# A change to a kernel

A Trainium2 kernel in raw Bass. Each change is traced through the code before it is run; then its result is given, and at the end why.

## The inputs

From the reference program:

~~~python
D_MODEL = 1024
BATCH = 1
SEQ = 512
DEPTH = 2
BLOCK = 128
A_HEADS = 8
A_HEAD_DIM = 64
A_WIDTH = A_HEADS * A_HEAD_DIM
DILATED = ((128, 1), (512, 4), (2048, 16))
B_WIDTH = D_MODEL - A_WIDTH
SCONV_WIDTH = 3
IN_SPLITS = (A_WIDTH, A_WIDTH, A_WIDTH, B_WIDTH, B_WIDTH, B_WIDTH)
IN_WIDTH = sum(IN_SPLITS)
RET_HEADS = 4
RET_KDIM = D_MODEL // RET_HEADS
RET_VDIM = 2 * D_MODEL // RET_HEADS
RET_CHUNK = 128
ROPE_BASE = 10000.0
D_FF = 2816
FFN_CONV_WIDTH = 3
EPS = 1e-6
N_EVEN = (DEPTH + 1) // 2
N_ODD = DEPTH // 2
HEAD_DIM = 64
NSA_HEADS = 8
NSA_KV_HEADS = 2
NSA_GROUP = NSA_HEADS // NSA_KV_HEADS
SB_HEADS = 8
CMP_BLOCK = 32
CMP_STRIDE = 16
SLC_BLOCK = 64
SLC_TOPK = 16
WINDOW = 512
WIN_QBLOCK = 128
SLC_QCHUNK = 64
SB_QBLOCK = 128
CONV_WIDTH = 3
ROPE_THETA = 10000.0
RMS_EPS = 1e-6
NEG_INF = -1e30
FORCE_BONUS = 1e4
NSA_WIDTH = NSA_HEADS * HEAD_DIM
KV_WIDTH = NSA_KV_HEADS * HEAD_DIM
SB_WIDTH = SB_HEADS * HEAD_DIM
IN_WIDTH_2 = sum(IN_SPLITS_2)
def setup_inputs(seed=0):
    out = dict(first_inputs(seed))
    for name, value in second_inputs(seed + 1).items():
        if name != "x":
            out[name + "_2"] = value
    return out
def setup_inputs(seed=0):
    import zlib
    import numpy as np
    out = dict(_drawn_inputs(seed))
    spreads = {}
    factors = {'even_q_gain': 8.0,
     'even_k_gain': 8.0,
     'ret_gn_gain': 5.057,
     'g_pre_mix_2': 2.805,
     'ck_pe_2': 8.0,
     'ck_b1_2': 26.536,
     'cv_pe_2': 8.0,
     'cv_b1_2': 35.29,
     'g_post_mix_2': 3.507,
     'g_pre_ffn_2': 3.097,
     'conv_b_2': 5.909,
     'g_post_ffn_2': 4.352}
    for name, (base, spread) in spreads.items():
        noise = np.random.default_rng([zlib.crc32(name.encode()), seed]).standard_normal(out[name].shape)
        drawn = base * np.exp(spread * noise) if base else spread * noise
        out[name] = jnp.asarray(drawn.astype(out[name].dtype))
    for name, factor in factors.items():
        out[name] = (out[name] * factor).astype(out[name].dtype)
    return out
~~~

## The kernel

This version passes the check below. Parts that the changes do not touch are left out, as marked.

~~~python
import math
from collections import namedtuple
from contextlib import ExitStack
import numpy as np
import concourse.bass as bass
from concourse import mybir
F32 = mybir.dt.float32
F32R = mybir.dt.float32r
I32 = mybir.dt.int32
ALU = mybir.AluOpType
ACT = mybir.ActivationFunctionType
AX = mybir.AxisListType
S = 512
NQ = 4
DT = 8
# ... lines 16 to 41 left out
        self.handle, self.count, self.at = handle, 0, {}
    def tell(self, *events, by=1):
        self.count += by
        for event in events:
            assert self.at.setdefault(event, self.count) == self.count, event
        return self.handle
# ... lines 48 to 50 left out
    def wait_ge(self, flag, event):
        if self.engine is None:
            return
        v = flag.at[event]
        if self.seen.get(id(flag), 0) < v:
            self.seen[id(flag)] = v
            self.engine.wait_ge(flag.handle, v)
# ... lines 58 to 60 left out
class Weights:
    def __init__(self):
        self.units, self.pieces, self.first, self.final, self.raws = [], [], {}, {}, {}
    def unit(self, src, width, piece):
        u = len(self.units)
        self.units.append((src, width, range(len(self.pieces), len(self.pieces) + width // piece if piece else len(self.pieces))))
        if piece:
            self.pieces += [(u, c, piece) for c in range(0, width, piece)]
    def stationary(self, src, u, keys, nk):
        base = len(self.pieces)
        for i in range(len(keys) * nk // 8):
            self.unit(src[u + i], UNIT, HALF)
        for i, k in enumerate(keys):
            self.first[k], self.final[k] = base + i * nk // 4, base + ((i + 1) * nk - 1) // 4
        return u + len(keys) * nk // 8
    def moving(self, src, u, key, n, per):
        self.first[key] = len(self.pieces)
        for k in range(0, DT, per):
            self.unit(src[u + k // per][:, 0:min(per, DT - k) * n], min(per, DT - k) * n, n)
        self.final[key] = len(self.pieces) - 1
    def raw(self, src, key):
        self.raws[key] = len(self.units)
        self.unit(src, UNIT, 0)
    def ahead(self, key):
        return min([self.final[key] + 3] + [self.final["n", l, 7] for l in range(2) if key[:2] == ("n", l)])
def weights(D):
    W = Weights()
# ... lines 88 to 95 stand in the diff
        W.stationary(D[f"w_up{f}"], u, [("up", f, i) for i in range(5, 2 * FT)], DT)
        W.stationary(D[f"w_down{f}"], 0, [("down", f, j) for j in range(DT)], FT)
    ffn(0)
    u = W.stationary(D["w_ret"], 0, [("r", "g")], 32)
    W.moving(D["w_ret_v"], 0, ("rv", 0), 512, 2)
    for h in range(4):
        u = W.stationary(D["w_ret"], u, [("rg", h, m) for m in range(4)], DT)
        if h < 3:
            u = W.stationary(D["w_ret"], u, [("rqk", h + 1, i) for i in range(4)], DT)
            W.moving(D["w_ret_v"], 4 * (h + 1), ("rv", h + 1), 512, 2)
    u = W.stationary(D["w_ret_out"], 0, [("ro", "g")], 48)
    W.stationary(D["w_ret_out"], u, [("ro", j) for j in range(3, DT)], 16)
    ffn(1)
    for l in range(2):
        u = W.stationary(D[f"w_in{l}"], 0, [("n", l, "g")], 40)
        u = W.stationary(D[f"w_in{l}"], u, [("n", l, j) for j in range(5, 8)], DT)
        for i in range(4):
            W.raw(D[f"w1_{l}"][i], ("w1", l, i))
        W.moving(D[f"w_tm{l}"], 0, ("tm", l), 280, 3)
        u = W.stationary(D[f"w_in{l}"], u, [("sb", l, j) for j in range(8)], DT)
        W.moving(D[f"w_sbv{l}"], 0, ("sbv", l), 512, 2)
        W.stationary(D[f"w_in{l}"], u, [("gm", l, j) for j in range(16)], DT)
        W.stationary(D[f"w_proj{l}"], 0, [("y", l, i) for i in range(16)], 4)
        W.stationary(D[f"w_out{l}"], 0, [("wo", l, j) for j in range(DT)], DT)
# ... lines 120 to 122 left out
class Kit:
    def wh(self, p, a, w):
        return self.WH[:, p % SPLIT * HALF + a:p % SPLIT * HALF + a + w]
    def wl(self, p, a, w):
        return self.WL[:, p % SPLIT * HALF + a:p % SPLIT * HALF + a + w]
    def raw(self, p):
        u, c, w = self.W.pieces[p]
        return self.RB[:, u % RING * UNIT + c:u % RING * UNIT + c + w]
    def slot(self, u):
        return self.RB[:, u % RING * UNIT:(u % RING + 1) * UNIT]
    def landed(self, u):
        return (self.F.land0, self.F.land1, self.F.land2, self.F.land3)[u % RING]
# ... lines 135 to 146 left out
    def den(self, t, u, a, n=1):
        at = 128 + 16 * (t % 2) + 4 * a + u
        return self.SM[:, at:at + n]
    def big(self, at, n=S):
        return self.BIG[:, at:at + n]
    def bigr(self, at, n=S):
        return self.BIGR[:, at:at + n]
    def cs(self, name, n=128):
        return self.C[:, CST[name]:CST[name] + n]
    def vec(self, name, i=0):
        return self.VC[:, VEC[name] + i:VEC[name] + i + 1]
    def up(self, i):
        return self.big((2 * FT - 1 - i) * S) if i < 10 else self.tmp(2 * i % 5)
# ... lines 160 to 165 left out
def bc(ap, dims):
    return bass.AP(ap.tensor, ap.offset, [list(ap.ap[0])] + [list(d) for d in dims])
def memory(nc, ctx):
    K = Kit()
    def sb(name, n, dt=F32):
        return ctx.enter_context(nc.sbuf_tensor(name, [128, n], dt))
    K.X = sb("x", DT * S)
    at = nc.sbuf_base
    K.XH = sb("xh", DT * S, F32R)
    K.XM = nc.alloc_sbuf_tensor_at("xm", [128, DT * S], F32, offset=at)
    K.XL = sb("xl", DT * S, F32R)
    K.RB = sb("ring", RING * UNIT)
    K.WH = sb("wh", SPLIT * HALF, F32R)
    K.WL = sb("wl", SPLIT * HALF, F32R)
# ... lines 180 to 186 stand in the diff
    K.ROPE = sb("rope", 2 * S)
    K.RSB = sb("rs", S)
    K.C = sb("cst", NCST)
    K.SM = sb("sm", 256)
    K.VC = sb("vec", NVEC)
    K.BK = [ctx.enter_context(nc.psum_tensor(f"bank{i}", [128, 512], F32)) for i in range(8)]
    K.F = Flags(*[Flag(ctx.enter_context(nc.semaphore(f"s_{name}"))) for name in FLAGS])
    K.place = {}
    B, BR, PP = K.BIG, K.BIGR, K.PP
# ... lines 196 to 202 stand in the diff
    K.RQ = [K.big(16384 + j * S) for j in range(4)]
    K.RV = B[:, 18432:20480]
    K.WT = [K.big(20480 + j * S) for j in range(4)]
    K.cosr, K.sinr = PP[:, 2048:2560], PP[:, 2560:3072]
    K.NQT = [K.big(j * S) for j in range(4)]
    K.KSL, K.KWN, K.KC, K.VCB = K.big(2048), K.big(2560), K.big(3072, 544), K.big(3616, 544)
    K.kcr, K.vcr = (t.rearrange("p (n r) -> p n r", r=16) for t in (K.KC, K.VCB))
    K.TM = K.big(4160, 1120)
    K.tmq = K.TM.rearrange("p (q n) -> p q n", q=NQ)
    K.SBQ = [K.big(5280 + j * S) for j in range(4)]
    K.SBK = [K.big(7328 + j * S) for j in range(4)]
    K.SBV, K.CS = K.big(9376, 2048), K.big(19616, 1024)
    K.GM = [K.big(11424 + j * S) for j in range(16)]
    K.ropes = [K.KC[:, 16:528], *K.NQT, K.KSL, K.KWN]
    K.hid, K.gates = K.big(20640, 128), K.big(20896, 96)
    K.gv = K.gates.rearrange("p (q n) -> p q n", q=NQ)
    K.kcc, K.vcc = K.big(20992, 64), B[0:64, 21056:21184]
    off = {3: 0, 2: 128, 1: 384, 0: 768}
    K.SPB = [K.big(2048 + off[0]), K.big(3328 + off[0]), K.big(20640 + off[0]), K.CS[:, 0:512]]
    K.SPH = [{kt: K.bigr(o + off[kt], S - 128 * kt) for kt in (1, 2, 3)} for o in (2048, 3328, 20640)]
    K.SPH.append({1: K.bigr(20128, 384), 2: K.bigr(4608, 256), 3: K.bigr(20512, 128)})
    K.SPL = [{kt: K.TMPR[:, o + off[kt]:o + off[kt] + S - 128 * kt] for kt in (1, 2, 3)} for o in (0, 768, 1536)]
    K.SPL.append({1: K.bigr(21920, 384), 2: K.TMPR[:, 2304:2560], 3: K.bigr(22304, 128)})
    K.TN = K.bigr(4864, 256)
# ... lines 227 to 229 left out
def even_steps(K):
    out = []
    for j in range(4):
        for qts in ((3,), (2, 0), (1,)):
            pairs = []
            for qt, at in zip(qts, (0, 384)):
                pairs.append([Unit(K.Q[j], K.Q[4 + j], lambda kt, h=2 * j + i: K.VT[:, kt * S + h * 64:kt * S + (h + 1) * 64],
                                   K.DIL, 64 * i, qt, at, ("qk", j), ("qk", 4 + j), ("freed", "e", "v", 3), True, True, None,
                                   None) for i in range(2)])
            out.append(Step(pairs, None, None, ("on", "e", j) if qts == (1,) else None, K.Q[j]))
    return out
def nsa_steps(K, l):
    out = []
    for j in range(4):
        for m, parts in enumerate((((3, 1, 0),), ((3, 2, 0),), ((2, 1, 0), (0, 1, 384)), ((2, 2, 0), (0, 2, 384)),
                                   ((1, 1, 0), (1, 2, 256)))):
            pairs = []
            for qt, br, at in parts:
                pair = []
                for kv in range(2):
                    h, v0 = 4 * kv + j, (br - 1) * 128 + 64 * kv
                    pair.append(Unit(K.NQT[j], (K.KSL, K.KWN)[br - 1], lambda kt, v0=v0: K.TM[:, kt * 280 + v0:kt * 280 + v0 + 64],
                                     K.cs("causal", 512), 64 * kv, qt, at, ("rope", l, 1 + j), ("rope", l, 4 + br),
                                     ("freed", "tm", l, 3), False, br == 2, K.gv[:, qt, 3 * h + br:3 * h + br + 1],
                                     ("gates", l)))
                pairs.append(pair)
            early = 0 if j == 0 and m == 0 else j + 1 if m == 2 and j < 3 else None
            out.append(Step(pairs, early, j if m == 0 else None, ("on", l, j) if m == 4 else None, K.NQT[j]))
    return out
# ... lines 259 to 265 stand in the diff
        ("n", 0): ("g_pre_mix_2", 0), ("f", 2): ("g_pre_ffn_2", 0), ("n", 1): ("g_pre_mix_2", 8), ("f", 3): ("g_pre_ffn_2", 8)}
POOLED = (("f", 2), ("n", 1), ("f", 3))
FUNC = (ACT.Silu, ACT.Silu, ACT.Gelu_apprx_tanh, ACT.Gelu_apprx_tanh)
def taps(K, f, i):
    c = i // 2 + i % 2 * FT
# ... lines 271 to 277 left out
def build(nc, D, out):
    with ExitStack() as ctx:
        K = memory(nc, ctx)
        K.D, K.out, K.W = D, out, weights(D)
# ... lines 282 to 301 left out
def sync_program(e, q, K):
    F, W = K.F, K.W
    e.dma_start(K.x(0), K.D["x"][:, 0:S]).then_inc(F.x0.tell("x", by=16), 16)
    for u, (src, width, pieces) in enumerate(W.units):
        if u >= RING:
            before = W.units[u - RING][2]
            for p in before:
                q.wait_ge(F.hi, ("piece", p))
                q.wait_ge(F.lo, ("piece", p))
            if len(before) == 0:
                q.wait_ge(F.attn, ("unit", u - RING))
        if u == 0:
            e.dma_start(K.slot(u)[:, 0:HALF], src[:, 0:HALF]).then_inc(F.first.tell("first", by=16), 16)
            e.dma_start(K.slot(u)[:, HALF:width], src[:, HALF:width]).then_inc(K.landed(u).tell(("unit", u), by=16), 16)
        else:
            e.dma_start(K.slot(u)[:, 0:width], src).then_inc(K.landed(u).tell(("unit", u), by=16), 16)
        if u == RING - 1:
            e.dma_start(K.VC[:, 8:NVEC], K.D["vec"][:, 8:NVEC]).then_inc(F.vec.tell("vec", by=16), 16)
            e.dma_start(K.C[:, :], K.D["cst"]).then_inc(F.cst.tell("cst", by=16), 16)
            e.dma_start(K.POSI, bass.AP(K.D["pos"].tensor, 0, [[0, 128], [1, S]])).then_inc(F.pos.tell("pos", by=16), 16)
            e.dma_start(K.DIL, K.D["dil"]).then_inc(F.dil.tell("dil", by=16), 16)
# ... lines 323 to 329 left out
    q.wait_ge(F.proj, ("tile", "down", 3, DT - 1))
def tensor_program(e, q, K):
    F, W, BK = K.F, K.W, K.BK
    vacated = {}
    at = [-1, 0]
    turn = [[5, 6, 7], 0]
    def empty(b):
        for flag, event in vacated.get(b, ()):
            q.wait_ge(flag, event)
# ... lines 339 to 342 left out
    def take():
        if at[1] == 0:
            at[0] += 1
        p, c = at[0], at[1]
        at[1] = (at[1] + 1) % 4
        return p, c
    def high(o, p, c, oh, start):
        if c == 0:
            q.wait_ge(F.hi, ("piece", p))
        e.matmul(o, K.wh(p, c * 128, 128), oh, start=start, stop=False, skip_group_check=True)
        if c == 0:
            q.wait_ge(F.lo, ("piece", p))
        e.matmul(o, K.wl(p, c * 128, 128), oh, start=False, stop=False, skip_group_check=True)
    def low(o, p, c, ol, stop, *events):
# ... lines 357 to 359 left out
        if events:
            m.then_inc(F.proj.tell(*events), 1)
# ... lines 362 to 369 left out
    def steps(key, nk, operand, freed, b=None, hooks={}):
        b = next_bank() if b is None else b
        K.place[key] = b
# ... lines 373 to 383 left out
        vacated[b] = [(freed, ("freed", *key))]
# ... lines 385 to 403 left out
    def by_token(key, n, s, flag, hooks={}):
        for k in range(DT):
            at[0] += 1
            p = at[0]
            q.wait_ge(F.hi, ("piece", p))
            q.wait_ge(F.act, ("xh", s, k))
            q.wait_ge(F.dve, ("xl", s, k))
            for i in range(NQ):
                if k == 0:
                    empty(i)
                    vacated[i] = [(flag, ("freed", *key, i))]
                c = slice(k * S + i * 128, k * S + (i + 1) * 128)
                o = BK[i][:, 0:n]
                e.matmul(o, K.XH[:, c], K.wh(p, 0, n), start=k == 0, stop=False)
                e.matmul(o, K.XL[:, c], K.wh(p, 0, n), start=False, stop=False)
                if i == 0:
                    q.wait_ge(F.lo, ("piece", p))
                m = e.matmul(o, K.XH[:, c], K.wl(p, 0, n), start=False, stop=k == DT - 1)
                events = [("tile", *key, i)] if k == DT - 1 else []
                if i == NQ - 1:
                    events.append(("piece", p))
                if events:
                    m.then_inc(F.proj.tell(*events), 1)
            if k in hooks:
                hooks[k]()
    def sums(s, slot, b=2, apart=None):
        q.wait_ge(F.pool if s in POOLED else F.dve, ("sq", s))
        q.wait_ge(F.cst, "cst")
        empty(b)
        vacated[b] = [(F.dve, ("ms", s))]
# ... lines 434 to 445 left out
        vacated[b] = [(freed, event)]
# ... lines 447 to 450 left out
    def norm(s, first=1, second=3):
# ... lines 452 to 458 left out
    def fills(gens):
        gens = list(gens)
        def fill(n):
            while n > 0 and gens:
                try:
                    next(gens[0])
                    n -= 1
                except StopIteration:
                    gens.pop(0)
        return fill
    half = [None]
    def soft(L, steps, fill, upto):
        n = len(steps)
        for t in range(n + 3):
# ... lines 473 to 500 left out
            if 0 <= t - 3 < n:
# ... lines 502 to 509 left out
                for pair in step.pairs:
                    for kt in range(pair[0].qt + 1):
                        for i, u in enumerate(pair):
# ... lines 513 to 520 left out
    def cmp_turn(l, j):
# ... lines 522 to 524 left out
        empty(b)
        for i in range(NQ):
            c0 = (4 * j + i) * 64
            m = e.transpose(BK[b][0:64, i * 128:(i + 1) * 128], K.CS[:, c0:c0 + 64], K.cs("ident"))
        m.then_inc(F.attn.tell(("ct", l, j)), 1)
        vacated[b] = [(F.act, ("ct", l, j))]
# ... lines 531 to 533 left out
    tile(("e", 3), DT, xn(s), F.dve, norm(s, 2, 4))
    for j in range(3):
        square_sums(j)
    for j in range(4, 8):
        tile(("e", j), DT, xn(s), F.dve)
# ... lines 539 to 559 stand in the diff
        q.wait_ge(F.act, ("oh", "e", k))
        return K.bigr(8192 + k * S)
    def mixed_low(k):
        q.wait_ge(F.dve, ("ol", "e", k))
        return K.bigr(12288 + k * S)
# ... lines 565 to 567 left out
    def hidden(f):
        def oh(k):
            q.wait_ge(F.act, ("hh", f, k))
            return K.bigr(k * S)
        def ol(k):
            q.wait_ge(F.dve, ("hl", f, k))
            return K.bigr((FT + k) * S)
# ... lines 575 to 639 left out
    for l in range(2):
        s = ("n", l)
        def rotated(r):
# ... lines 643 to 645 left out
            e.matmul(BK[b][:, :], K.cs("rot"), K.tmp(2 * r % 4), start=True, stop=True).then_inc(F.attn.tell(("rot", l, r)), 1)
# ... lines 647 to 658 left out
        for i in range(2):
# ... lines 660 to 666 left out
            for part in range(2):
                u = W.raws["w1", l, 2 * i + part]
                q.wait_ge(K.landed(u), ("unit", u))
# ... lines 670 to 675 left out
                m.then_inc(F.attn.tell(("cmp", l, i, part), ("unit", u)), 1)
# ... lines 677 to 712 left out
        fill = fills(steps(("gm", l, j), DT, xn(s), F.dve) for j in range(16))
# ... lines 714 to 766 left out
        vacated[4] = [(F.act, half[0])]
# ... lines 768 to 782 left out
def scalar_program(e, q, K):
    F, W, BK = K.F, K.W, K.BK
    nxt = [0]
    def hi_to(p):
        while nxt[0] <= min(p, len(W.pieces) - 1):
            i = nxt[0]
            nxt[0] += 1
            u, c, w = W.pieces[i]
            if i == 0:
                q.wait_ge(F.first, "first")
            else:
                q.wait_ge(K.landed(u), ("unit", u))
            if i >= SPLIT:
                q.wait_ge(F.proj, ("piece", i - SPLIT))
            e.activation(K.wh(i, 0, w), K.raw(i), ACT.Copy, bias=0.0, scale=1.0).then_inc(F.hi.tell(("piece", i)), 1)
    def hi_for(key):
        hi_to(W.ahead(key))
    def prescale(s, j):
        e.activation(K.xh(j), K.x(j), ACT.Copy, bias=0.0, scale=K.vec(GAIN[s][0], GAIN[s][1] + j)).then_inc(
            F.act.tell(("xh", s, j)), 1)
    def square(s, j, src):
        e.activation(K.tmp(j % 3), src, ACT.Square, bias=0.0, scale=1.0).then_inc(F.act.tell(("sq", s, j)), 1)
    def rs_row(s):
        q.wait_ge(F.stat, ("spread", s))
        e.activation(K.RSB[:, :], BK[3][:, :], ACT.Copy, bias=0.0, scale=1.0).then_inc(F.act.tell(("rs", s)), 1)
# ... lines 808 to 820 left out
    def square_qk(j):
# ... lines 822 to 824 left out
        e.activation(K.tmp(j % 5), K.Q[j], ACT.Square, bias=0.0, scale=1.0).then_inc(F.act.tell(("qksq", j)), 1)
    def by_token(key, n, dst, s, accum=None, hooks={}):
        for k in range(DT):
            hi_to(W.first[key] + k + 3)
            if k in hooks:
                hooks[k]()
        q.wait_ge(F.pool, ("rsn", s))
        for i in range(NQ):
            q.wait_ge(F.proj, ("tile", *key, i))
            if accum is None:
                e.activation(dst(i), BK[i][:, 0:n], ACT.Copy, bias=0.0, scale=K.SM[:, 224 + i:225 + i]).then_inc(
                    F.act.tell(("freed", *key, i)), 1)
            else:
                e.activation(dst(i), BK[i][:, 0:n], ACT.Identity, bias=0.0, scale=K.SM[:, 224 + i:225 + i],
                             accum_out=accum[:, i:i + 1]).then_inc(F.act.tell(("freed", *key, i)), 1)
    def soft(L, steps, after):
        n = len(steps)
        for t in range(n + 3):
            if t < n:
                j = steps[t].early
                if j is not None:
# ... lines 846 to 848 left out
                    e.activation(K.cp(j)[0:64, :], K.bank(("ct", L[1], j))[0:64, :], ACT.Copy, bias=0.0, scale=1.0).then_inc(
# ... lines 850 to 857 left out
            if 0 <= t - 2 < n:
                for i in range(2):
# ... lines 860 to 863 left out
                    e.activation(K.pt(2 * (t - 2) + i)[:, 0:w], BK[2 + i][:, 0:w], ACT.Copy, bias=0.0, scale=1.0).then_inc(
                        F.act.tell(("pt", L, t - 2, i)), 1)
            if 0 <= t - 3 < n and steps[t - 3].done is not None:
                q.wait_ge(F.attn, ("values", L, t - 3))
                e.activation(steps[t - 3].out, BK[4][:, :], ACT.Copy, bias=0.0, scale=1.0).then_inc(
                    F.act.tell(steps[t - 3].done), 1)
    def split(s, srcs, j0):
        for j, (src, flag, event) in enumerate(srcs, j0):
            q.wait_ge(flag, event)
            e.activation(K.xh(j), src, ACT.Copy, bias=0.0, scale=1.0).then_inc(F.act.tell(("xh", s, j)), 1)
    s = ("e",)
    def first_tile(j):
# ... lines 876 to 880 left out
        if j == 0:
            hi_to(0)
        square(s, j, K.x(j))
    e.dma_start(K.VC[:, 0:8], K.D["vec"][:, 0:8]).then_inc(F.gain.tell("gain", by=16), 16)
    for i, (j0, j1) in enumerate(((1, 2), (2, 4), (4, 6), (6, 8))):
        e.dma_start(K.X[:, j0 * S:j1 * S], K.D["x"][:, j0 * S:j1 * S]).then_inc(
# ... lines 887 to 891 left out
    for j in range(3):
        square_qk(j)
    for j in range(3, 8):
        hi_for(("e", j))
        square_qk(j)
# ... lines 897 to 911 stand in the diff
        if t == 13:
            mixed(2)
    q.wait_ge(F.dve, "cos")
    soft(("e", 0), even_steps(K), sconv_to)
    q.wait_ge(F.attn, ("values", ("e", 0), 11))
    e.dma_start(K.PP[:, 0:6 * S], K.D["ret"]).then_inc(F.ret.tell("ret", by=16), 16)
# ... lines 918 to 929 left out
    def ffn(f, late, feed):
        s = ("f", f)
        def begin(i):
# ... lines 933 to 938 left out
            e.activation(K.tmp((2 * i + 1) % 5), K.up(i), ACT.Identity, bias=b, scale=w[2]).then_inc(
                F.act.tell(("tap", f, i)), 1)
        def end(i):
            j, t = i // 2, K.tmp((2 * i + 1) % 5)
            if i % 2 == 0:
                q.wait_ge(F.dve, ("taps", f, i))
                e.activation(t, t, FUNC[f], bias=0.0, scale=1.0).then_inc(F.act.tell(("gate", f, j)), 1)
            else:
                q.wait_ge(F.dve, ("glu", f, j))
                e.activation(K.bigr(j * S), t, ACT.Copy, bias=0.0, scale=1.0).then_inc(F.act.tell(("hh", f, j)), 1)
# ... lines 949 to 980 left out
    def ret_square(h):
        for m in range(4):
            q.wait_ge(F.dve, ("oa", h, m))
            e.activation(K.tmp(1 + m), K.OA[4 * h + m], ACT.Square, bias=0.0, scale=1.0).then_inc(F.act.tell(("rsq", h, m)), 1)
    def ret_out(h, m):
        q.wait_ge(F.dve, ("og", h, m))
        e.activation(K.bigr((4 * h + m) * S), K.tmp(m), ACT.Copy, bias=0.0, scale=1.0).then_inc(
# ... lines 988 to 990 left out
    for h in range(4):
        for m in range(4):
            hi_for(("rg", h, m))
            q.wait_ge(F.dve, ("freed", "rg", h, m))
            e.activation(K.GA[4 * h + m], K.GA[4 * h + m], ACT.Silu, bias=0.0, scale=1.0).then_inc(
# ... lines 996 to 1005 left out
    def post(s, key):
        for j in range(DT):
            hi_for((*key, j))
            q.wait_ge(F.proj, ("tile", *key, j))
# ... lines 1010 to 1020 left out
    for l in range(2):
# ... lines 1022 to 1028 left out
        for i in range(2):
            q.wait_ge(F.attn, ("cmp", l, i, 1))
            e.activation(K.hb(i), BK[i][:, 0:64], ACT.Copy, bias=0.0, scale=1.0).then_inc(F.act.tell(("hb", l, i)), 1)
# ... lines 1032 to 1034 left out
            e.activation(K.hid[:, 64 + 32 * i:95 + 32 * i], K.hid[:, 32 * i:32 * i + 31], ACT.Gelu_apprx_tanh,
                         bias=K.SM[:, 160 + i:161 + i], scale=1.0).then_inc(F.act.tell(("gel", l, i)), 1)
        def compressed():
            for kv in range(2):
# ... lines 1039 to 1041 left out
                e.activation(K.vcc[r, 64 * kv:64 * kv + 64], BK[5 + kv][r, 0:64], ACT.Copy, bias=0.0,
                             scale=1.0).then_inc(F.act.tell(("vcc", l, kv), *([("vcc", l)] if kv else [])), 1)
            q.wait_ge(F.dve, ("zero", l))
            e.activation(K.kcc[0:64, 0:31], BK[4][0:64, 0:31], ACT.Copy, bias=0.0, scale=1.0).then_inc(
                F.act.tell(("kc0", l)), 1)
            e.activation(K.kcc[64:128, 32:63], BK[4][64:128, 0:31], ACT.Copy, bias=0.0, scale=1.0).then_inc(
# ... lines 1048 to 1051 left out
        e.activation(K.gv, K.tmq[:, :, 256:280], ACT.Exp, bias=0.0, scale=-1.0).then_inc(F.act.tell(("gexp", l)), 1)
        q.wait_ge(F.dve, ("csub", l))
        c2d = bc(K.CS, [[32, 32], [1, 31]])
        e.activation(c2d, c2d, ACT.Exp, bias=0.0, scale=1.0).then_inc(F.act.tell(("cexp", l)), 1)
# ... lines 1056 to 1063 left out
        e.activation(K.TN, K.C[:, CST["tri"]:CST["tri"] + 256], ACT.Copy, bias=0.0, scale=1.0).then_inc(F.act.tell(("tn", l)), 1)
        for t in range(18):
            pair = (2 * t, 2 * t + 1)
            kt = 3 - t % 4
            if t < 16:
                if t and (t - 1) % 4 < 3:
                    for n in (2 * t - 2, 2 * t - 1):
# ... lines 1071 to 1074 left out
                        e.activation(K.SPH[m % 4][kt1], K.pr(n)[:, 0:S - kt1 * 128], ACT.Copy, bias=0.0, scale=1.0).then_inc(
                            F.act.tell(("sph", l, n)), 1)
                for n in pair:
                    a = K.pr(n)[:, 0:S - kt * 128]
                    q.wait_ge(F.dve, ("zmin", l, n))
                    e.activation(a, a, ACT.Exp, bias=0.0, scale=1.0).then_inc(F.act.tell(("zexp", l, n)), 1)
                for n in pair:
                    a = K.pr(n)[:, 0:S - kt * 128]
                    q.wait_ge(F.act, ("zexp", l, n))
                    e.activation(a, a, ACT.Ln, bias=K.cs("ones", 1), scale=1.0).then_inc(F.act.tell(("zln", l, n)), 1)
            merge_to(fill_nsa(22) + 4 * (t + 1))
            if 0 <= t - 1 < 16:
                for n in (2 * t - 2, 2 * t - 1):
# ... lines 1088 to 1091 left out
                    e.activation(K.pt(n)[:, 0:w], BK[n % 4][:, 0:w], ACT.Exp, bias=0.0, scale=1.0).then_inc(
                        F.act.tell(("w", l, n)), 1)
            if t == 17:
                q.wait_ge(F.proj, ("tile", "gm", l, 15))
                split(("y", l), [(K.NQT[j], F.act, ("on", l, j)) for j in range(4)], 0)
            if 0 <= t - 2 < 16 and (t - 2) % 4 == 3:
                j = (t - 2) // 4
                q.wait_ge(F.attn, ("pv", l, 2 * t - 3))
                e.activation(K.SBQ[j], BK[4][:, :], ACT.Copy, bias=0.0, scale=1.0).then_inc(F.act.tell(("os", l, j)), 1)
        split(("y", l), [(K.SBQ[j], F.act, ("os", l, j)) for j in range(4)], 4)
        for m in range(DT):
            for i in range(2):
                q.wait_ge(F.dve, ("freed", "gm", l, m + 8 * i))
                e.activation(K.GM[m + 8 * i], K.GM[m + 8 * i], ACT.Sigmoid, bias=0.0, scale=1.0).then_inc(
# ... lines 1106 to 1108 left out
            e.activation(K.bigr(m * S), K.GM[m], ACT.Copy, bias=0.0, scale=1.0).then_inc(F.act.tell(("yh", l, m)), 1)
# ... lines 1110 to 1112 left out
def vector_program(e, q, K):
    F, W, BK = K.F, K.W, K.BK
    nxt = [0]
    def lo_to(p):
        while nxt[0] <= min(p, len(W.pieces) - 1):
            i = nxt[0]
            nxt[0] += 1
            w = W.pieces[i][2]
            q.wait_ge(F.hi, ("piece", i))
            e.tensor_tensor(K.wl(i, 0, w), K.raw(i), K.wh(i, 0, w).bitcast(F32), ALU.subtract).then_inc(
                F.lo.tell(("piece", i)), 1)
    def lo_for(key):
        lo_to(W.ahead(key))
    def prescale(s, j):
        q.wait_ge(F.act, ("xh", s, j))
        e.scalar_tensor_tensor(out=K.xl(j), in0=K.x(j), scalar=K.vec(GAIN[s][0], GAIN[s][1] + j),
                               in1=K.xh(j).bitcast(F32), op0=ALU.mult, op1=ALU.subtract).then_inc(
# ... lines 1130 to 1136 left out
    def mean_square(s, n, b=2, width=NQ):
        q.wait_ge(F.stat, ("sums", s))
        e.tensor_scalar(K.SM[:, 0:width], BK[b][:, 0:width], 1.0 / n, EPS, ALU.mult, ALU.add).then_inc(
# ... lines 1140 to 1156 left out
    def times_rs(dst, key, s, *events):
        q.wait_ge(F.proj, ("tile", *key))
        q.wait_ge(F.act, ("rs", s))
        e.tensor_tensor(dst, K.bank(key)[:, :], K.RSB[:, :], ALU.mult).then_inc(F.dve.tell(("freed", *key), *events), 1)
    def by_token(key, hooks={}):
        for k in range(DT):
            lo_to(W.first[key] + k + 3)
            if k in hooks:
                hooks[k]()
# ... lines 1166 to 1196 left out
    def split(s, srcs, j0):
        for j, src in enumerate(srcs, j0):
            q.wait_ge(F.act, ("xh", s, j))
            e.tensor_tensor(K.xl(j), src, K.xh(j).bitcast(F32), ALU.subtract).then_inc(F.dve.tell(("xl", s, j)), 1)
# ... lines 1201 to 1207 left out
    def qk_tile(j):
# ... lines 1209 to 1211 left out
        times_rs(K.Q[j], key, s, ("qkraw", j))
# ... lines 1213 to 1219 left out
    T0, T1, T2 = (K.PP[:, i * S:(i + 1) * S] for i in (1, 2, 3))
# ... lines 1221 to 1224 left out
    e.tensor_scalar(T0, T0, K.cs("invf", 1), None, ALU.mult).then_inc(F.dve.tell("a1"), 1)
# ... lines 1226 to 1228 left out
    e.tensor_scalar(T1, T1, 12582912.0, None, ALU.subtract).then_inc(F.dve.tell("a3"), 1)
    c1 = 6.28125
    c2 = float(np.float32(np.round((2 * math.pi - c1) * 2 ** 21) / 2 ** 21))
    for i, c in enumerate((c1, c2, 2 * math.pi - c1 - c2)):
# ... lines 1233 to 1236 left out
    e.tensor_scalar(T0, T0, 3.1415925, -3.1415925, ALU.min, ALU.max).then_inc(F.dve.tell("angle"), 1)
    q.wait_ge(F.act, "half sin")
    e.tensor_tensor(T2, T2, T2, ALU.mult).then_inc(F.dve.tell("sin2"), 1)
    q.wait_ge(F.dve, "sin2")
    e.tensor_scalar(K.ROPE[:, 0:S], T2, -2.0, 1.0, ALU.mult, ALU.add).then_inc(F.dve.tell("cos"), 1)
# ... lines 1242 to 1252 stand in the diff
        c, t = K.tmp(2 * j % 4), K.tmp((2 * j + 1) % 4)
        w = [K.vec("sconv", 3 * j + n) for n in range(3)]
        key = ("ec", f)
        if part == 0:
            times_rs(c, key, s, ("c0", j))
            q.wait_ge(F.dve, ("c0", j))
            e.tensor_tensor(c, c, K.RSB[:, :], ALU.mult).then_inc(F.dve.tell(("c1", j)), 1)
        elif part == 1:
            q.wait_ge(F.proj, ("tile", *key))
# ... lines 1262 to 1271 left out
        else:
            q.wait_ge(F.dve, ("t2", j))
            e.tensor_tensor(t, t, K.RSB[:, :], ALU.mult).then_inc(F.dve.tell(("t3", j)), 1)
            q.wait_ge(F.proj, ("tile", *key))
# ... lines 1276 to 1278 left out
    def mixed(k):
        q.wait_ge(F.act, ("oh", "e", k))
        e.tensor_tensor(K.bigr(12288 + k * S), K.Q[k - 4] if k >= 4 else K.BT[k], K.bigr(8192 + k * S).bitcast(F32),
                        ALU.subtract).then_inc(F.dve.tell(("ol", "e", k)), 1)
    def sconv_to(t):
        steps = fill_even(min(t, 14))
        while done[0] < steps // 8:
# ... lines 1286 to 1292 stand in the diff
        if t == 14:
            mixed(2)
    q.wait_ge(F.act, "half sin")
    q.wait_ge(F.dil, "dil")
    soft(("e", 0), even_steps(K), sconv_to)
    for k in range(3, DT):
        mixed(k)
    def residual(key, s):
        for j in range(DT):
# ... lines 1302 to 1304 left out
            q.wait_ge(F.proj, ("tile", *at))
# ... lines 1306 to 1311 left out
    def ffn(f, late, feed):
# ... lines 1313 to 1335 left out
        def rest(j):
            q.wait_ge(F.act, ("hh", f, j))
            e.tensor_tensor(K.bigr((FT + j) * S), K.tmp((4 * j + 3) % 5), K.bigr(j * S).bitcast(F32), ALU.subtract).then_inc(
# ... lines 1339 to 1377 left out
    def rotate(h, which):
        keys = [("r", "g", 2 * which + i) if h == 0 else ("rqk", h, 2 * which + i) for i in range(2)]
        for i in range(2):
            q.wait_ge(F.proj, ("tile", *keys[i]))
# ... lines 1382 to 1392 left out
    def centre(h):
        for i in range(NQ):
            q.wait_ge(F.act, ("freed", "rv", h, i))
            e.tensor_scalar(K.SM[:, 148 + i:149 + i], K.SM[:, 144 + i:145 + i], -1.0 / 512, None, ALU.mult).then_inc(
# ... lines 1397 to 1399 left out
            e.tensor_scalar(v, v, K.SM[:, 148 + i:149 + i], None, ALU.add).then_inc(F.dve.tell(("rvc", h, i)), 1)
# ... lines 1401 to 1411 left out
    def ret_low(h, m):
        n = 4 * h + m
        q.wait_ge(F.act, ("oh", n))
        e.tensor_tensor(K.bigr(8192 + n * S), K.tmp(m), K.bigr(n * S).bitcast(F32), ALU.subtract).then_inc(
# ... lines 1416 to 1424 left out
    e.tensor_tensor(K.cosr, K.cosr, K.RSB[:, :], ALU.mult).then_inc(F.dve.tell("cosr"), 1)
    e.tensor_tensor(K.sinr, K.sinr, K.RSB[:, :], ALU.mult).then_inc(F.dve.tell("sinr"), 1)
# ... lines 1427 to 1429 left out
    for h in range(4):
        for kt in range(NQ):
            w = S - kt * 128
            q.wait_ge(F.attn, ("rs", h, kt))
            e.tensor_tensor(K.WT[kt][:, 0:w], BK[kt][:, 0:w], K.PP[:, h * 512:h * 512 + w], ALU.mult).then_inc(
# ... lines 1435 to 1486 left out
    for l in range(2):
        s = ("n", l)
        q.wait_ge(F.proj, ("tile", "down", 1 + l, DT - 1))
# ... lines 1490 to 1516 left out
        for i in range(2):
            hb, bias = K.hb(i), K.SM[:, 160 + i:161 + i]
            q.wait_ge(F.act, ("hb", l, i))
            e.tensor_tensor(bias, hb[:, 0:1], hb[:, 63:64], ALU.add).then_inc(F.dve.tell(("hbias", l, i)), 1)
            q.wait_ge(F.dve, ("hbias", l, i))
            e.tensor_tensor(bias, bias, K.vec("b1", 2 * l + i), ALU.add).then_inc(F.dve.tell(("hbias1", l, i)), 1)
# ... lines 1523 to 1530 left out
        e.memset(bc(K.CS[:, 31:32], [[32, 32], [1, 1]]), 0.0).then_inc(F.dve.tell(("zero", l)), 1)
# ... lines 1532 to 1539 left out
        for b in range(2):
# ... lines 1541 to 1546 left out
            m.then_inc(F.dve.tell(("cs", l, b)), 1)
# ... lines 1548 to 1550 left out
        q.wait_ge(F.dve, ("cs", l, 1))
        e.tensor_reduce(cm, call, AX.X, ALU.max).then_inc(F.dve.tell(("cmax", l)), 1)
        q.wait_ge(F.dve, ("cmax", l))
        e.tensor_tensor(call, call, cmb, ALU.subtract).then_inc(F.dve.tell(("csub", l)), 1)
# ... lines 1555 to 1577 left out
        for j in range(8):
            key = ("sb", l, j)
            lo_for(key)
            if j < 4:
                q.wait_ge(F.proj, ("tile", *key))
# ... lines 1583 to 1588 left out
        def merge_to(steps):
            steps = min(128, steps)
# ... lines 1591 to 1597 left out
        for t in range(18):
            if t < 16:
# ... lines 1600 to 1607 left out
                if t and (t - 1) % 4 < 3:
                    for n in (2 * t - 2, 2 * t - 1):
                        kt1, m1 = 3 - n % 8 // 2, (n // 8 * 2 + n % 2) % 4
                        q.wait_ge(F.act, ("sph", l, n))
                        e.tensor_tensor(K.SPL[m1][kt1], K.pr(n)[:, 0:S - kt1 * 128], K.SPH[m1][kt1].bitcast(F32),
                                        ALU.subtract).then_inc(F.dve.tell(("spl", l, n)), 1)
# ... lines 1614 to 1623 left out
        for m in range(DT):
            lo_for(("y", l, 2 * m))
            for i in range(2):
# ... lines 1627 to 1629 left out
                q.wait_ge(F.proj, ("tile", *key))
# ... lines 1631 to 1635 left out
            e.tensor_tensor(K.bigr((8 + m) * S), K.GM[m], K.bigr(m * S).bitcast(F32), ALU.subtract).then_inc(
# ... lines 1637 to 1652 left out
def gpsimd_program(e, q, K):
    F = K.F
    def root(s, at, width=NQ):
        q.wait_ge(F.dve, ("ms", s))
        q.wait_ge(F.cst, "cst")
        e.tensor_tensor(K.SM[:, at:at + width], K.SM[:, 0:width], K.cs("mhalf", width), ALU.pow).then_inc(
# ... lines 1659 to 1662 left out
    e.tensor_tensor(K.SM[:, 64:128], K.SM[:, 0:64], K.cs("mhalf", 64), ALU.pow).then_inc(F.pool.tell("qkrs"), 1)
# ... lines 1664 to 1722 left out
def constants():
# ... lines 1724 to 1756 left out
    ang = inv[:, None] * np.arange(512, dtype=np.float32)[None, :]
    ret[:, 2048:2560] = np.cos(ang.astype(np.float64))
    ret[:, 2560:3072] = np.sin(ang.astype(np.float64))
    inv = (np.float32(10000.0) ** (-np.arange(32, dtype=np.float32) / np.float32(32))).astype(np.float32)
    put("invf", np.tile(inv, 4)[:, None])
# ... lines 1762 to 1768 stand in the diff
    t = w.reshape(k // 128, 128, m // 128, 128).transpose(2, 0, 1, 3)
    if order is not None:
        t = t[order]
    t = np.concatenate([t[:head].transpose(1, 0, 2, 3).reshape(-1, 128, 128), t[head:].reshape(-1, 128, 128)])
    t = t.reshape(-1, 8, 128, 128).transpose(0, 2, 1, 3)
# ... lines 1774 to 1785 left out
def kernel(**inputs):
# ... lines 1787 to 1789 left out
    cst, sel, dil, ret = constants()
    arr = {"cst": cst, "sel": sel[None], "dil": dil, "ret": ret}
# ... lines 1792 to 1794 left out
    def put(name, x, at=0):
# ... lines 1796 to 1810 left out
    put("q_gain", np.tile(a["even_q_gain"][0], 2)[:, None])
    put("k_gain", np.tile(a["even_k_gain"][0], 2)[:, None])
# ... lines 1813 to 1816 left out
    arr["w_even"] = tiles(w, order, 3)
# ... lines 1818 to 1852 left out
    arrays, D = {}, {}
    for name, x in arr.items():
        x = np.ascontiguousarray(x)
        arrays[f"in_{name}"] = x
        D[name] = nc.dram_tensor(f"in_{name}", x.shape, mybir.dt.from_np(x.dtype), kind="ExternalInput").ap()
# ... lines 1858 to 1862 left out
~~~

## The check

Each version is built for the chip and then run in the instruction-level simulator with its race detector on. The run must end, and the outputs must be finite and agree with the reference within bounds. A version can fail by a data race, a semaphore race, a deadlock, NaN or inf, wrong values, a read of memory that it has not written, or a refusal by the build. The simulator fills memory that was never written with NaN and refuses most reads of bytes that still belong to an earlier tile.

## Change 1, to the kernel above

~~~diff
--- before.py
+++ after.py
@@ -88,8 +88,9 @@
     u = W.stationary(D["w_even"], 0, [("e", "g")], 24)
     u = W.stationary(D["w_even"], u, [("e", j) for j in range(3, 8)], DT)
     W.moving(D["w_even_v"], 0, ("e", "v"), 512, 2)
-    W.raw(D["sel"][0], "sel")
-    W.stationary(D["w_even"], u, [("ec", j) for j in range(12)], DT)
+    u = W.stationary(D["w_even"], u, [("ec", 0)], DT)
+    W.stationary(D["sel"], 0, ["sel"], DT)
+    W.stationary(D["w_even"], u, [("ec", j) for j in range(1, 12)], DT)
     W.stationary(D["w_even_out"], 0, [("eo", j) for j in range(DT)], DT)
     def ffn(f):
         u = W.stationary(D[f"w_up{f}"], 0, [("up", f, "g")], 40)
@@ -180,7 +181,9 @@
     at = nc.sbuf_base
     K.BIG = sb("big", 22528)
     K.BIGR = nc.alloc_sbuf_tensor_at("bigr", [128, 22528], F32R, offset=at)
+    at = nc.sbuf_base
     K.PP = sb("pp", 10 * S)
+    PPR = nc.alloc_sbuf_tensor_at("ppr", [128, 10 * S], F32R, offset=at)
     at = nc.sbuf_base
     K.TMP = sb("tmp", 5 * S)
     K.TMPR = nc.alloc_sbuf_tensor_at("tmpr", [128, 5 * S], F32R, offset=at)
@@ -196,7 +199,8 @@
     K.Q = [K.big(j * S) for j in range(8)]
     K.VT = B[:, 4096:6144]
     K.BT = [K.big(6144 + j * S) for j in range(4)]
-    K.DIL, K.RT = K.big(20640), B[0:16, 21152:21664]
+    K.DIL, K.RT = K.big(20640), K.bigr(21152)
+    K.HL, K.HLR = PP[:, 2048:2240], PPR[:, 2048:2240]
     K.POSI = PP[:, 0:S].bitcast(I32)
     K.GA = [K.big(j * S) for j in range(16)]
     K.OA = [K.big(8192 + j * S) for j in range(16)]
@@ -259,7 +263,7 @@
 def width(step):
     return sum((pair[0].qt + 1) * 128 for pair in step.pairs)
 def fill_even(t):
-    return 6 * (t + 1) + min(t + 4, 6)
+    return 8 + 88 * (t + 1) // 15
 def fill_nsa(t):
     return 2 * (t + 1) + (t + 1) // 2
 GAIN = {("e",): ("even_norm", 0), ("f", 0): ("ffn_norm", 0), ("r",): ("odd_norm", 0), ("f", 1): ("ffn_norm", 8),
@@ -539,21 +543,27 @@
         square_sums(j - 1)
     turn[0] = [5, 6, 7]
     by_token(("e", "v"), 512, s, F.act, {1: lambda: square_sums(7)})
-    q.wait_ge(F.pool, "qkrs")
+    q.wait_ge(F.dve, "qklow")
     for i in range(NQ):
-        m = e.transpose(BK[4][0:16, i * 128:(i + 1) * 128], K.SM[:, 64 + 16 * i:80 + 16 * i], K.cs("ident"))
+        m = e.transpose(BK[4][0:48, i * 128:(i + 1) * 128], K.HL[:, 48 * i:48 * i + 48], K.cs("ident"))
     m.then_inc(F.attn.tell("qkrow"), 1)
     fill = fills(steps(("ec", i), DT, xn(s), F.dve) for i in range(12))
-    fill(3)
-    u = W.raws["sel"]
-    q.wait_ge(K.landed(u), ("unit", u))
+    fill(8)
     q.wait_ge(F.act, "qkrow")
-    for j in range(8):
-        empty(j % 2)
-        m = e.matmul(BK[j % 2][:, :], K.slot(u)[0:16, j * 128:(j + 1) * 128], K.RT, start=True, stop=True)
-        m.then_inc(F.attn.tell(("sel", j), *([("unit", u)] if j == 7 else [])), 1)
-        vacated[j % 2] = [(F.dve, ("qk", j))]
+    for n, j in enumerate((0, 4, 1, 5, 2, 6, 3, 7)):
+        b = n % 4
+        empty(b)
+        p, c = take()
+        if c == 0:
+            q.wait_ge(F.hi, ("piece", p))
+        m = e.matmul(BK[b][:, :], K.wh(p, c * 128, 128), K.RT, start=True, stop=True)
+        if c == 3:
+            m.then_inc(F.proj.tell(("piece", p), ("sel", j)), 1)
+        else:
+            m.then_inc(F.proj.tell(("sel", j)), 1)
+        vacated[b] = [(F.dve, ("qk", j))]
     half[0] = "qkrow"
+    vacated[4] = []
     soft(("e", 0), even_steps(K), fill, fill_even)
     vacated[4] = [(F.act, half[0])]
     def mixed(k):
@@ -897,15 +907,22 @@
     q.wait_ge(F.dve, "angle")
     e.activation(K.ROPE[:, S:2 * S], K.PP[:, S:2 * S], ACT.Sin, bias=0.0, scale=1.0).then_inc(F.act.tell("sin"), 1)
     e.activation(K.PP[:, 3 * S:4 * S], K.PP[:, S:2 * S], ACT.Sin, bias=0.0, scale=0.5).then_inc(F.act.tell("half sin"), 1)
-    by_token(("e", "v"), 512, lambda i: K.VT[:, i * S:(i + 1) * S], s)
+    def qk_high():
+        q.wait_ge(F.pool, "qkrs")
+        q.wait_ge(F.dve, "qkzero")
+        e.activation(bc(K.HLR, [[48, 4], [1, 16]]), bc(K.SM[:, 64:128], [[16, 4], [1, 16]]), ACT.Copy, bias=0.0,
+                     scale=1.0).then_inc(F.act.tell("qkhigh"), 1)
+    by_token(("e", "v"), 512, lambda i: K.VT[:, i * S:(i + 1) * S], s, None, {6: qk_high})
+    hi_to(W.first["e", "v"] + DT + 2)
     q.wait_ge(F.attn, "qkrow")
-    e.activation(K.RT, BK[4][0:16, :], ACT.Copy, bias=0.0, scale=1.0).then_inc(F.act.tell("qkrow"), 1)
+    e.activation(K.RT[0:48, :], BK[4][0:48, :], ACT.Copy, bias=0.0, scale=1.0).then_inc(F.act.tell("qkrow"), 1)
+    hi_to(W.final["sel"] + 3)
     def mixed(k):
         q.wait_ge(F.act if k >= 4 else F.dve, ("on", "e", k - 4) if k >= 4 else ("bt", k))
         e.activation(K.bigr(8192 + k * S), K.Q[k - 4] if k >= 4 else K.BT[k], ACT.Copy, bias=0.0, scale=1.0).then_inc(
             F.act.tell(("oh", "e", k)), 1)
     def sconv_to(t):
-        hi_to(W.first["ec", 0] + (fill_even(min(t, 14)) - 1) // 4 + 3)
+        hi_to(W.first["sel"] + (fill_even(min(t, 14)) - 1) // 4 + 3)
         if t == 12:
             mixed(0)
             mixed(1)
@@ -1242,11 +1259,18 @@
     lo_to(W.first["e", "v"] + 1 + 3)
     q.wait_ge(F.stat, ("qksq", 7))
     e.tensor_scalar(K.SM[:, 0:64], BK[4][:, 0:64], 1.0 / 64, EPS, ALU.mult, ALU.add).then_inc(F.dve.tell("qkms"), 1)
-    by_token(("e", "v"))
+    e.tensor_scalar(K.RT, K.RSB[:, :], 0.0, None, ALU.mult).then_inc(F.dve.tell("qkrt"), 1)
+    e.memset(K.HL, 0.0).then_inc(F.dve.tell("qkzero"), 1)
+    def qk_low():
+        q.wait_ge(F.act, "qkhigh")
+        e.tensor_tensor(bc(K.HL[:, 32:192], [[48, 4], [1, 16]]), bc(K.SM[:, 64:128], [[16, 4], [1, 16]]),
+                        bc(K.HL, [[48, 4], [1, 16]]), ALU.subtract).then_inc(F.dve.tell("qklow"), 1)
+    by_token(("e", "v"), {6: qk_low})
+    lo_to(W.final["sel"] + 2)
     q.wait_ge(F.vec, "vec")
-    for j in range(8):
-        q.wait_ge(F.attn, ("sel", j))
-        e.scalar_tensor_tensor(out=K.Q[j], in0=K.Q[j], scalar=K.vec("q_gain" if j < 4 else "k_gain"), in1=BK[j % 2][:, :],
+    for n, j in enumerate((0, 4, 1, 5, 2, 6, 3, 7)):
+        q.wait_ge(F.proj, ("sel", j))
+        e.scalar_tensor_tensor(out=K.Q[j], in0=K.Q[j], scalar=K.vec("q_gain" if j < 4 else "k_gain"), in1=BK[n % 4][:, :],
                                op0=ALU.mult, op1=ALU.mult).then_inc(F.dve.tell(("qk", j)), 1)
     def sconv(f):
         j, part = f // 3, f % 3
@@ -1286,7 +1310,7 @@
             lo_to(W.final["ec", done[0]] + 3)
             sconv(done[0])
             done[0] += 1
-        lo_to(W.first["ec", 0] + (steps - 1) // 4 + 3)
+        lo_to(W.first["sel"] + (steps - 1) // 4 + 3)
         if t == 13:
             mixed(0)
             mixed(1)
@@ -1762,7 +1786,7 @@
     sel = np.zeros((128, 1024), np.float32)
     for j in range(8):
         for i in range(128):
-            sel[2 * j + i // 64, j * 128 + i] = 1
+            sel[[2 * j + i // 64, 32 + 2 * j + i // 64], (0, 2, 4, 6, 1, 3, 5, 7)[j] * 128 + i] = 1
     return c, sel, dil.astype(np.float32), ret
 def tiles(w, order=None, head=0):
     k, m = w.shape
~~~

### Trace

1. Hunks in order.
 - weights: `sel` changes from a raw unit to a stationary key between ("ec", 0) and ("ec", 1).
 - memory: an F32R alias `PPR` of PP; `RT` becomes all 128 rows of BIGR 21152..21664; `HL`/`HLR` sit at PP 2048..2240.
 - `fill_even`: new formula.
 - tensor: wait on "qklow", 48-row transposes into bank 4, `fill(8)`, and a selection loop over banks 0..3 that uses `take()`, F.hi and F.proj.
 - scalar: `qk_high`, a 48-row copy to RT, extra `hi_to` calls.
 - vector: "qkrt", "qkzero", `qk_low`, `lo_to`, a new order for the qk multiplies.
 - constants: each sel column gets a second 1, and the column blocks are permuted.

2. Piece numbers. Let f = `W.first["e","v"]`. `moving` gives eight pieces f..f+7 (units U..U+3). ("ec", 0) holds f+8, f+9 (U+4), sel holds f+10, f+11 (U+5), ("ec", 1) holds f+12, f+13 (U+6), and ("ec", 2) starts at f+14 (U+7). `D["sel"]` is `sel[None]`, so `src[0]` is [128, 1024]. `W.raws["sel"]` has lost its reader along with its writer. The PE takes v, ec0 (8 takes), sel (8 takes), ec1, which matches if each fill step is one take. The body of `steps` is left out, but `steps // 8` in `sconv_to` counts that way.

3. Does `fill_even` agree with the prefill? fill_even(-1) = 8 + 0 = 8, equal to `fill(8)`; the old value was 3, equal to `fill(3)`. At t=0: 8 + 88//15 = 13. At t=7: 8 + 704//15 = 54. At t=14: 96 = 12·8. For step 9, `first["sel"] + 8//4` = f+12, the first ec1 piece, so the lookahead offset is right.

4. Are the selection values right? n runs over j = 0,4,1,5,2,6,3,7, and the column map (0,2,4,6,1,3,5,7) sends j=0 to 0, j=4 to 1, j=1 to 2, j=7 to 7. The multiply reads `BK[n % 4]` in the same order. Rows 2j+i//64 and 32+2j+i//64 pick high and low. `HL` columns 48i..48i+15 hold high, 48i+32..48i+47 hold low, and the last low column is 32+144+15 = 191, in range. Columns 16..31 are zero by `e.memset(K.HL, 0.0)`; RT rows 48..127 are zero by `e.tensor_scalar(K.RT, K.RSB[:, :], 0.0, ...)`, with RSB written by `rs_row` before earlier `times_rs` reads. Values hold.

5. Are HL and RT ordered? "qkzero" precedes `qk_high` through `q.wait_ge(F.dve, "qkzero")`. `qk_low` waits "qkhigh", and the transposes wait "qklow", whose F.dve count includes "qkrt" and "qkzero". ACT writes `RT[0:48]` after F.attn "qkrow", and the PE reads it after F.act "qkrow". DIL ends at 20640+512 = 21152, where RT starts. T2 ends at PP 2048, where HL starts. The later PP DMA waits for attention values. The matmul operands are F32R on both sides, and the transpose is F32 on both. These close.

6. Is there a deadlock? ACT at k=6 issues up to f+9, then "qkhigh"; DVE reaches f+9, then waits for it. The pool "qkrs" follows "qkms", which needs only `square_sums(7)` at PE k=1. After `by_token`, `hi_to(f+10)` is a no-op, since k=7 already reached f+10. ACT then copies RT and runs `hi_to(f+14)`. The PE runs sel n=0..3 with only F.hi, RT and the ("freed","e","v",i) events, so piece f+10 retires without DVE's multiplies. DVE's `lo_to(f+13)` needs hi(f+13), which needs ec0 to retire if SPLIT is 4. n=4 waits qk of n=0, and DVE gets there. No cycle appears.

7. Who protects the WH slot of a sel piece? `hi_to` writes `K.wh(i)` after `q.wait_ge(F.proj, ("piece", i - SPLIT))` and the landing only. DVE's `lo_to` reads that slot: `K.raw(i, ...)`-minus-`K.wh(i, 0, w).bitcast(F32)`. For ordinary pieces the PE waits `F.lo` ("piece", p) inside `high`, so the retirement of p also proves that DVE's read of wh(p) is over. The new sel loop waits F.hi only: `if c == 0: q.wait_ge(F.hi, ("piece", p))`, then matmuls, then `m.then_inc(F.proj.tell(("piece", p), ("sel", j)), 1)`. Can ACT then overwrite wh before DVE has read it?

8. SPLIT's value is in lines left out. Size bounds it: X, XH, XL and the ring (RING 4, as four landing flags suggest) make 64 KiB, BIG 88, PP 20, TMP 10, ROPE 4, RSB 2, SM 1, together 189 KiB. WH plus WL cost 4 KiB per slot, and the constants include causal 512, 256 from `tri` on, ident 128 and rot 128 columns, 4 KiB. SPLIT 8 would need 225 KiB, above the 224 KiB active per partition that the Trainium skill's SBUF page gives. The lookahead of 3 asks for at least 4. So 4 is the natural value.

9. Second sel piece, f+11: n=7 retires it, and n=4 waited F.dve ("qk", 0), issued on DVE after `lo_to(W.final["sel"] + 2)`. DVE is a strict FIFO, so lo(f+11) is covered.

10. First sel piece, f+10: n=3 retires it. The PE's preceding waits are F.hi (f+10), F.act "qkrow", act frees of banks 0..3, F.lo up to f+9 for ec0, and F.dve "qklow". DVE issues "qklow" at hook k=6, after `lo_to(f+9)`; lo(f+10) comes at k=7, after it. No PE wait covers lo(f+10).

11. ACT's other paths at SPLIT 4: hi(f+14) waits proj for f+10 and the landing of U+7. That DMA waited hi and lo of U+3's pieces, f+6 and f+7. hi(f+11..f+13) wait on f+7, f+8, f+9. None reaches lo(f+10). ACT's write of hi(f+14) into the slot DVE reads for lo(f+10) is thus unordered. Unlike the others, this suspicion stays open: in time DVE is likely far ahead, but no semaphore says so. The Trainium skill's overview states that engines are parallel and synchronise only through semaphores.

12. RB is safe, since the sync program waits both `F.hi` and `F.lo` for each piece of a unit. PSUM banks: bank 4 is read by ACT before "qkrow", which the PE awaits, so `vacated[4] = []` loses nothing. Banks 0..3 pass to soft with dve ("qk", j).

13. Weighing. Numbers, indices and liveness hold. The one fault found is the missing lo wait in the sel loop: WH slot of f+10, read by DVE, rewritten by ACT. A race detector that follows semaphore order should report it, ahead of any wrong value. The doubt lies in the unseen SPLIT. Forecast: a data race.

Verdict before the run: it fails with a data race (chance of passing: 23 in 100).

### Result

The version read memory that it had not written, or went out of bounds.

~~~text
RuntimeError: Attempt to read data for sbuf tensor pp (id: 15) accessed memory that's potentially conflicting with
  - ppr_51 (line 186, 
~~~

## Trying a fix

The message says that a read through `pp` met bytes held by `ppr_51`, the alias allocated at line 186; the rest is cut and names no instruction. `qk_high` writes the 16 high columns of each group of 48 through `K.HLR`, a view of `ppr`. `qk_low` then reads them as `bc(K.HL, ...)`, a view of `pp`, and the transposes read `K.HL[:, 48 * i:48 * i + 48]`, where `memset` and `qk_low` had written the rest through `pp`. The change's split definition of `K.HL` and `K.HLR` set this off. The fix puts all 48 columns under one owner: every write and read has to use `ppr`, with an F32 view where raw bits are read. The missing F.lo wait of steps 7 to 11 is a separate hazard at the likely SPLIT of 4 and is closed too.

~~~diff
--- before.py
+++ after.py
@@ -201,5 +201,5 @@
     K.BT = [K.big(6144 + j * S) for j in range(4)]
     K.DIL, K.RT = K.big(20640), K.bigr(21152)
-    K.HL, K.HLR = PP[:, 2048:2240], PPR[:, 2048:2240]
+    K.HLR = PPR[:, 2048:2240]
     K.POSI = PP[:, 0:S].bitcast(I32)
     K.GA = [K.big(j * S) for j in range(16)]
@@ -546,5 +546,5 @@
     q.wait_ge(F.dve, "qklow")
     for i in range(NQ):
-        m = e.transpose(BK[4][0:48, i * 128:(i + 1) * 128], K.HL[:, 48 * i:48 * i + 48], K.cs("ident"))
+        m = e.transpose(BK[4][0:48, i * 128:(i + 1) * 128], K.HLR[:, 48 * i:48 * i + 48].bitcast(F32), K.cs("ident"))
     m.then_inc(F.attn.tell("qkrow"), 1)
     fill = fills(steps(("ec", i), DT, xn(s), F.dve) for i in range(12))
@@ -557,4 +557,5 @@
         if c == 0:
             q.wait_ge(F.hi, ("piece", p))
+            q.wait_ge(F.lo, ("piece", p))
         m = e.matmul(BK[b][:, :], K.wh(p, c * 128, 128), K.RT, start=True, stop=True)
         if c == 3:
@@ -1261,9 +1262,9 @@
     e.tensor_scalar(K.SM[:, 0:64], BK[4][:, 0:64], 1.0 / 64, EPS, ALU.mult, ALU.add).then_inc(F.dve.tell("qkms"), 1)
     e.tensor_scalar(K.RT, K.RSB[:, :], 0.0, None, ALU.mult).then_inc(F.dve.tell("qkrt"), 1)
-    e.memset(K.HL, 0.0).then_inc(F.dve.tell("qkzero"), 1)
+    e.memset(K.HLR.bitcast(F32), 0.0).then_inc(F.dve.tell("qkzero"), 1)
     def qk_low():
         q.wait_ge(F.act, "qkhigh")
-        e.tensor_tensor(bc(K.HL[:, 32:192], [[48, 4], [1, 16]]), bc(K.SM[:, 64:128], [[16, 4], [1, 16]]),
-                        bc(K.HL, [[48, 4], [1, 16]]), ALU.subtract).then_inc(F.dve.tell("qklow"), 1)
+        e.tensor_tensor(bc(K.HLR[:, 32:192], [[48, 4], [1, 16]]), bc(K.SM[:, 64:128], [[16, 4], [1, 16]]),
+                        bc(K.HLR, [[48, 4], [1, 16]]).bitcast(F32), ALU.subtract).then_inc(F.dve.tell("qklow"), 1)
     by_token(("e", "v"), {6: qk_low})
     lo_to(W.final["sel"] + 2)
~~~

All 192 columns are now written and read through `ppr`, and the later users of the range, the even attention first and then the `ret` DMA, write it through `pp` before `pp` reads it. The low part is rounded to F32R one copy earlier, which should change nothing. The F.lo wait cannot close a cycle: both sel pieces are split on DVE before its first qk multiply. Remaining risks are the bitcast of a strided view and a fault in left-out lines, so passing is likely but not sure. Chance of passing: 79 in 100.

The patched version passed the check.

The run confirms that one owner for the bytes satisfies the check; the patched version was not run on a chip. Those hunks only quiet the check, but for earlier rounding of the low part. "every write and read has to use `ppr`" is too strong: one owner is enough. The F.lo wait, untested alone and resting on a guessed SPLIT, makes the PE wait for DVE, needlessly for the second sel piece by step 9.

## Why change 1 failed

The deciding rule comes from the message and the check's description: most reads of bytes last written under one tensor are refused when made under an overlapping one. Before the change, PP had no second name, and the transposes read `K.SM` directly, so no such pair of names existed here.

Checker only, for this fault: by the code both names are one address with 4-byte elements, and semaphores order "qkzero", "qkhigh", "qklow" and the transposes. No run on a chip shows it (not run).

The trace in hindsight. Step 5 went wrong. It asked only about order, address ranges and dtype and closed with "the transpose is F32 on both", never asking under which tensor each byte was last written. The check's words, "refuses most reads of bytes that still belong to an earlier tile", and the kernel's idiom show it: `K.bigr(8192 + k * S).bitcast(F32)` and `K.wh(i, 0, w).bitcast(F32)` read an F32R write back through its own tensor.

Steps 7 to 11 named another fault, the missing F.lo wait before a sel piece retires. The message neither confirms nor refutes it, and step 13's forecast of a data race is not what the run reported. The patched version adds `q.wait_ge(F.lo, ("piece", p))`, so its pass does not settle whether the race was there.

Step 8 does not establish SPLIT. Its sums rule out 8 against 224 KiB, but its own 189 + 4 KiB leaves room for a SPLIT of 5, 6 or 7 too. Step 7 also misquoted `K.raw(i)` as `K.raw(i, ...)`.

To carry over. When a change adds a second tensor over the same SBUF bytes, list for each byte the tensor name of its last write and of the next read. Under this checker a bitcast of the writing tensor is accepted where the overlapping name is refused.
